# A change to a kernel

A Trainium2 kernel in raw Bass. Each change is traced through the code before it is run; then its result is given, and at the end why.

## The inputs

From the reference program:

~~~python
D_MODEL = 1024
BATCH = 1
SEQ = 128
DEPTH = 2
DEC_BATCH = 1
DEC_SEQ = 512
PAST_LEN = 128
GRID_W = 64
D_MIX = D_MODEL
D_ATTN = D_MIX // 2
D_CONV = D_MIX - D_ATTN
N_HEADS = 4
HEAD_DIM = D_ATTN // (2 * N_HEADS)
V_DIM = 2 * HEAD_DIM
CONV_W = 3
D_FF = 2816
ROPE_BASE = 10000.0
EPS = 1e-6
Q_BLOCK = 128
N_MOD = 6
D_IN = 3 * D_ATTN + 3 * D_CONV
SPLITS = (D_ATTN, 2 * D_ATTN, 3 * D_ATTN, 3 * D_ATTN + D_CONV, 3 * D_ATTN + 2 * D_CONV)
kernel_name = 'hybrid_diffattn_shortconv_dit_step'
_drawn_inputs = setup_inputs
def setup_inputs(seed: int = 0) -> dict:
    key = jax.random.key(seed)
    ks = jax.random.split(key, 24)
    f32 = jnp.float32
    nrm = lambda k, shape, s: jax.random.normal(k, shape, f32) * s
    return {
        'x_prompt': nrm(ks[0], (BATCH, SEQ, D_MODEL), 1.0),
        'x_sample': nrm(ks[1], (DEC_BATCH, DEC_SEQ, D_MODEL), 1.0),
        'cache_k': nrm(ks[2], (DEC_BATCH, DEPTH, PAST_LEN, N_HEADS, 2, HEAD_DIM), 1.0),
        'cache_v': nrm(ks[3], (DEC_BATCH, DEPTH, PAST_LEN, N_HEADS, V_DIM), 1.0),
        'c': nrm(ks[4], (DEC_BATCH, D_MODEL), 1.0),
        'c_ctx': nrm(ks[5], (D_MODEL,), 1.0),
        'w_mod': nrm(ks[6], (DEPTH, D_MODEL, N_MOD * D_MODEL), D_MODEL ** -0.5),
        'b_mod': nrm(ks[7], (DEPTH, N_MOD * D_MODEL), 0.02),
        'norm1_g': 1.0 + nrm(ks[8], (DEPTH, D_MODEL), 0.02),
        'w_in': nrm(ks[9], (DEPTH, D_MODEL, D_IN), D_MODEL ** -0.5),
        'q_norm_g': 1.0 + nrm(ks[10], (DEPTH, HEAD_DIM), 0.02),
        'k_norm_g': 1.0 + nrm(ks[11], (DEPTH, HEAD_DIM), 0.02),
        'lambda_q1': nrm(ks[12], (DEPTH, HEAD_DIM), 0.1),
        'lambda_k1': nrm(ks[13], (DEPTH, HEAD_DIM), 0.1),
        'lambda_q2': nrm(ks[14], (DEPTH, HEAD_DIM), 0.1),
        'lambda_k2': nrm(ks[15], (DEPTH, HEAD_DIM), 0.1),
        'subln_g': 1.0 + nrm(ks[16], (DEPTH, V_DIM), 0.02),
        'conv_w': nrm(ks[17], (DEPTH, CONV_W, D_CONV), CONV_W ** -0.5),
        'conv_norm_g': 1.0 + nrm(ks[18], (DEPTH, D_CONV), 0.02),
        'w_out': nrm(ks[19], (DEPTH, D_MIX, D_MODEL), D_MIX ** -0.5),
        'norm2_g': 1.0 + nrm(ks[20], (DEPTH, D_MODEL), 0.02),
        'w_up': nrm(ks[21], (DEPTH, D_MODEL, 2 * D_FF), D_MODEL ** -0.5),
        'ffn_conv_w': nrm(ks[22], (DEPTH, CONV_W, 2 * D_FF), CONV_W ** -0.5),
        'w_down': nrm(ks[23], (DEPTH, D_FF, D_MODEL), D_FF ** -0.5),
    }
def setup_inputs(seed=0):
    import zlib
    import numpy as np
    out = dict(_drawn_inputs(seed))
    spreads = {}
    factors = {'norm1_g': 2.932,
     'q_norm_g': 8.0,
     'lambda_q1': 3.171,
     'lambda_q2': 4.166,
     'lambda_k2': 5.615,
     'subln_g': 6.35,
     'conv_norm_g': 5.401,
     'norm2_g': 3.163}
    for name, (base, spread) in spreads.items():
        noise = np.random.default_rng([zlib.crc32(name.encode()), seed]).standard_normal(out[name].shape)
        drawn = base * np.exp(spread * noise) if base else spread * noise
        out[name] = __import__('jax').numpy.asarray(drawn.astype(out[name].dtype))
    for name, factor in factors.items():
        out[name] = (out[name] * factor).astype(out[name].dtype)
    return out
~~~

## The kernel

This version passes the check below. Parts that the changes do not touch are left out, as marked.

~~~python
import math
from contextlib import ExitStack
import concourse.bass as bass
import numpy as np
from concourse import mybir
F32 = mybir.dt.float32
F32R = mybir.dt.float32r
ALU = mybir.AluOpType
ACT = mybir.ActivationFunctionType
AX = mybir.AxisListType
ds = bass.ds
P = 128
D = 1024
KT = D // P
DEPTH = 2
# ... lines 16 to 27 left out
NT = len(TOK_TILES)
# ... lines 29 to 32 left out
B_RMS = [(5, 6), (5, 6), (3, 4)]
B_SUM, C_SUM = 6, 400
# ... lines 35 to 46 left out
CHUNKS = [6, 6, 5, 5]
# ... lines 48 to 62 left out
LAST = DEPTH - 1
POOL_FULL = 2
GAP_A = [10] * LAST + [6]
def load_order(l):
    order = []
    for n in range(2, N_SPLIT):
# ... lines 69 to 73 left out
        elif l < LAST and n >= O_U + 2:
            order.append(("pair", n - O_U + 4))
    if l < LAST:
# ... lines 77 to 79 left out
def pair_home(l, h):
    if h == GAP_A[l] + 1:
        return "x"
    return "t" if h >= 6 and h % 2 == 0 else "p"
def pair_landed(l, h):
    homes = [(i, j) for i in range(DEPTH) for j in range(2, GAP_A[i] + 2) if pair_home(i, j) == pair_home(l, h)]
# ... lines 86 to 97 left out
def down_banks(c, m):
    last = bank_set(s_gates(c)[-1])
    other = BANKS[1 - last][0:2]
    return [other, (2, 5), BANKS[last][0:2]][m % 3]
# ... lines 102 to 123 left out
HALVES = 24
N_SMALL = 8
N_ROWS = 10
YT_BANKS = [6, 7, 0, 1, 3, 4, 2, 5, 6, 7]
YT_EARLY = 3
YT_WAITS = {0: 4, 2: 6, 4: 7, NT: KT}
OT_BANKS = [2, 3, 4, 0, 1]
MOD_BANK = 7
PRE_SLOT = {0: 0, 4: 2, 1: 1, 5: 3, 2: 4, 6: 5, 3: 6, 7: 7}
def mod_bank(l, h):
    return 2 if l is not None and h == GAP_A[l] + 1 else MOD_BANK
def sum_bank(l, h):
    return 4 if l and h == 1 else mod_bank(l, h)
LAM_INIT = [0.8 - 0.6 * math.exp(-0.3 * i) for i in range(DEPTH)]
def hybrid_step(nc, x_prompt, x_sample, cache_k, cache_v, c_sample, c_ctx, w_mod, b_mod, norm1_g, w_in, q_norm_g,
# ... lines 139 to 141 left out
    with ctx:
        def sb(name, shape, dt=F32, scope=None):
            return (scope or ctx).enter_context(nc.sbuf_tensor(name, shape, dt))
        def sem(name):
            return ctx.enter_context(nc.semaphore(name))
# ... lines 147 to 151 left out
        w_hi = sb("w_hi", [P, 2, SLOT], F32R)
        w_lo = sb("w_lo", [P, 2, SLOT], F32R)
        rms5 = sb("rms5", [P, NT])
# ... lines 155 to 161 stand in the diff
        junk = sb("junk", [P, VD])
        rope = sb("rope", [P, 2, 4, HD])
        vecs = sb("vecs", [P, DEPTH, V_N])
# ... lines 165 to 249 left out
        ps = ctx.enter_context(nc.psum_tensor("ps", [P, 8, 512], F32))
# ... lines 251 to 278 left out
                                                       sem("setup_read"))
        lam_ready, lam_exp, cT_ready = sem("lam_ready"), sem("lam_exp"), sem("cT_ready")
        xT_full, xT_read = sem("xT_full"), sem("xT_read")
# ... lines 282 to 288 stand in the diff
                             "qkT_full", "qkT_read", "v_ready"))
        nk_out = sem("nk_out")
        conv_full, cg_read, xb_read = sem("conv_full"), sem("cg_read"), sem("xb_read")
# ... lines 292 to 294 left out
        orms_ready, on_ready, oT_full, oT_hi, oT_read, mix_ready = (
            sem(s) for s in ("orms_ready", "on_ready", "oT_full", "oT_hi", "oT_read", "mix_ready"))
# ... lines 297 to 332 left out
        def _(sp):
            def load(b, src, t0, tiles, cols, width):
                hf = tiles // 2
                dst = raw[:, b, 0:tiles * width].rearrange("p (t n) -> p t n", n=width)
                for s in range(2):
                    sp.dma_start(dst[:, s * hf:(s + 1) * hf, :],
                                 src[:, ds(t0 + s * hf, hf), ds(cols, width)]).then_inc(raw_full[b], 16)
# ... lines 340 to 344 left out
            sp.dma_start(ident[:, :], ident_in).then_inc(id_in, 16)
# ... lines 346 to 369 left out
            for l in range(DEPTH):
# ... lines 371 to 487 left out
                def down_block(c, q):
                    last = s_gates(c)[-1]
                    if q == 0:
                        sp.wait_ge(up_lo[1], su(l, last) + 1)
                        for b in (2, 4):
                            sp.wait_ge(sum_full[b], summed(l, last))
                        sp.wait_ge(sum5_ready, su(l, last) + 1)
                    elif q == 1:
                        sp.wait_ge(up_lo[3], su(l, last) + 1)
# ... lines 497 to 506 left out
                if l < LAST:
# ... lines 508 to 519 left out
        def _(pool):
# ... lines 521 to 534 left out
            for l in range(DEPTH):
# ... lines 536 to 547 left out
                def add_block(dst, src, which):
                    pool.dma_start(raw_f[:, BLK * dst:BLK * (dst + 1)], raw_f[:, BLK * src:BLK * (src + 1)],
                                   accum_op=ALU.add).then_inc(sum_full[which], 16)
                def first_sum(g):
                    a22, b = a22_block(g), s1_block(g)
                    pool.wait_ge(blk_full[a22], loaded(l, g, a22))
# ... lines 554 to 560 stand in the diff
                    pool.wait_ge(xr_ready, KT * l + k + 1)
                    part = hfull[:, k, C_PROMPT:C_PROMPT + SEQ]
                    nc.gpsimd.tensor_scalar(part, part, gain[:, k, 0:1], modv[:, 3, k, 0:1], ALU.mult, ALU.add
                                            ).then_inc(hp_ready, 1)
                first_sum(FIRST)
                for g in S_GATES:
# ... lines 567 to 575 left out
                    nc.gpsimd.tensor_tensor(b5, b5, b2, ALU.add).then_inc(sum5_ready, 1)
# ... lines 577 to 589 left out
        def _(pe):
            mm = nc.tensor.matmul
            homes = {"p": (mod_p, modp_full), "t": (mod_t, modt_full), "x": (mod_x, modx_full)}
            def gemm(out, b, kt, width, col, mov_hi, mov_lo):
                wh = w_hi[:, b, 0:kt * width].rearrange("p (t n) -> p t n", n=width)
                wl = w_lo[:, b, 0:kt * width].rearrange("p (t n) -> p t n", n=width)
                for k in range(kt):
                    mm(out, wh[:, k, col:col + P], mov_hi(k), start=k == 0, stop=False)
                    mm(out, wh[:, k, col:col + P], mov_lo(k), start=False, stop=False)
                    ins = mm(out, wl[:, k, col:col + P], mov_hi(k), start=False, stop=k == kt - 1)
                return ins
            def mod_sum(l, h, u, b):
                if b in homes:
                    buf, full = homes[b]
                    pe.wait_ge(full, pair_landed(l, h))
                    wu = buf[:, u, :].rearrange("p (t n) -> p t n", n=UC)
                    if b != "x" and u == 0:
                        pe.wait_ge(mod_ready, MOD_LAYER_G * l + h + MOD_PRE_G)
                elif b == "q":
                    pe.wait_ge(modq_full[2 * h + u], 16 * (l + 1))
                    wu = mod_q[:, 2 * h + u, :].rearrange("p (t n) -> p t n", n=UC)
                    if u == 0 and not (l and h):
                        pe.wait_ge(mod_ready, MOD_LAYER_G * l + h + MOD_PRE_G)
                else:
                    if h and u == 0:
                        pe.wait_ge(mod_ready, h)
                    pe.wait_ge(pre_full[h + 4 * u], 32)
                    wu = pre_unit(h + 4 * u).rearrange("p (t n) -> p t n", n=UC)
                for part in range(2):
                    for q in range(4):
                        k = 4 * part + q
                        ins = mm(ps[QUAD * q:QUAD * (q + 1), sum_bank(l, h), u * UC:(u + 1) * UC], cT[:, k, :],
                                 wu[:, k, :], start=part == 0, stop=part == 1)
                ins.then_inc(mod_used, 1)
            def mod_turn(l, h):
                if l is None:
                    pe.wait_ge(row_read, h + 1)
                else:
                    pe.wait_ge(row_read, MOD_LAYER_G * l + h + (MOD_PRE_G + 1))
                if l and h == 1:
                    pe.wait_ge(mod_ready, MOD_LAYER_G * l + MOD_PRE_G + 1)
                for t in range(4):
                    ins = nc.tensor.transpose(ps[:, mod_bank(l, h), t * P:(t + 1) * P],
                                              mod_row[:, t * P:(t + 1) * P], ident[:, :])
                ins.then_inc(modT_full, 1)
# ... lines 635 to 640 stand in the diff
                        pe.wait_ge(sq_ready, 16 * l + KT * (1 + which // 2))
                    for t in range(NT):
                        c0 = C_SUM + NT * last + t
                        ins = mm(ps[:, B_SUM, c0:c0 + 1], part[:, TOK_TILES[t]:TOK_TILES[t] + P], ones[:, 0:1],
                                 start=True, stop=True)
                ins.then_inc(stat_full, 1)
            def spread(l, which, t0=0, t1=NT):
# ... lines 648 to 657 stand in the diff
            pe.sem_inc(unit_done[1], 1)
            pe.sem_inc(stat_full, 1)
            def turn_out(j):
# ... lines 661 to 665 left out
                for s in range(4):
                    ins = nc.tensor.transpose(ps[:, YT_BANKS[j], s * P:(s + 1) * P],
                                              x[:, 4 * kh + s, TOK_TILES[t]:TOK_TILES[t] + P], ident[:, :])
                ins.then_inc(yT_full, 1)
            def pre_sum(h):
                for u in range(2):
                    mod_sum(None, h, u, None)
            def x_sample(ks):
                for k in ks:
# ... lines 675 to 677 left out
                    for t in range(4):
                        ins = nc.tensor.transpose(ps[:, bank, t * P:(t + 1) * P], xin[:, 1 + t, k * P:(k + 1) * P],
                                                  ident[:, :])
                    ins.then_inc(xT_full, 1)
            def idle_products(n):
                for _ in range(n):
                    mm(ps[:, 6, 0:P], ones[:, :], ones[:, :], start=True, stop=True)
# ... lines 685 to 688 left out
            for j in range(2):
                for t in range(4):
                    ins = nc.tensor.transpose(ps[:, j, t * P:(t + 1) * P],
                                              xin[:, 0, (4 * j + t) * P:(4 * j + t + 1) * P], ident[:, :])
# ... lines 693 to 697 left out
            nc.tensor.transpose(ps[:, 7, 0:P], crow[:, :], ident[:, :]).then_inc(setup_full, 1)
# ... lines 699 to 704 left out
            for l in range(DEPTH):
                for r in range(3):
                    ins = nc.tensor.transpose(ps[:, 5 + l, r * P:(r + 1) * P], vrow[:, l, r, :], ident[:, :])
                ins.then_inc(setup_full, 1)
            pe.wait_ge(xT_read, 2 + 5)
            mm(ps[:, 1, 0:256], ones[0:1, :], brow[0:1, 512:768], start=True, stop=True)
            mm(ps[:, 0, :], ones[0:1, :], brow[0:1, 0:512], start=True, stop=True).then_inc(setup_full, 1)
# ... lines 712 to 718 left out
            for l in range(DEPTH):
# ... lines 720 to 840 left out
                def qk_scores(i):
# ... lines 842 to 846 left out
                    if t == 0:
                        for s in range(2):
                            ins = mm(scores[:, s * N_KEY:s * N_KEY + SEQ],
# ... lines 850 to 855 left out
                    for j, parts in enumerate((((512, N_KEY), (384, N_KEY)), ((0, 512), (0, 384)))):
                        for n, (ql, kl) in enumerate(((0, 0), (0, 1), (1, 0))):
                            for s, (a, e) in enumerate(parts):
                                if s and j and n == 0:
                                    pe.wait_ge(bank3_first, (ROUNDS - NH) * l + (hd * (NT - 1) + t))
                                ins = mm(scores[:, s * N_KEY + a:s * N_KEY + e],
# ... lines 862 to 868 left out
                def transposes(i):
# ... lines 870 to 872 left out
                    for j in range(len(key_tiles(i))):
                        ins = nc.tensor.transpose(probsT[:, j * P:(j + 1) * P], probs[:, i % 2, 0, j * P:(j + 1) * P],
                                                  ident[:, :])
                    ins.then_inc(aT_full, 1)
                def pv(i):
# ... lines 878 to 883 left out
                    for j, kt in enumerate(tiles):
                        ins = mm(ps[:, 7, 0:VD], aT[:, j * P:(j + 1) * P], v[:, kt, hd * VD:(hd + 1) * VD],
# ... lines 886 to 889 left out
                for i in range(HALVES):
                    conv_half(i)
                    if i == 0:
                        mod_turn(l, 5)
# ... lines 894 to 896 left out
                    if 2 <= i < ROUNDS + 2:
                        pv(i - 2)
                    if 1 <= i < ROUNDS + 1:
# ... lines 900 to 911 stand in the diff
                                  for half in (w_hi, w_lo))
                        out = ps[:, 2 * j + h, 0:HALF]
                        for k in range(k0, k1):
                            if n == 0 and j == 0 and k >= 4:
                                pe.wait_ge(mix_ready, MIXN * l + (4 * h + k - 3))
                            hh, hl = (part[:, k, h * HALF:(h + 1) * HALF] for part in (h_hi, h_lo))
                            mm(out, wh[:, k, :], hh, start=k == 0, stop=False)
                            mm(out, wh[:, k, :], hl, start=False, stop=False)
                            ins = mm(out, wl[:, k, :], hh, start=False, stop=k == KT - 1)
                        if k1 == KT and h:
                            ins.then_inc(unit_done[b] if j else out_full, 1)
                    if n == 0:
                        pe.wait_ge(x_ready, 16 * l + 8)
                        pe.wait_ge(oT_read, NT * l + 3)
                        chain(1, 0, 0, 4)
                        spread(l, 1)
                        pe.wait_ge(oT_read, NT * l + NT)
                        chain(1, 1, 0, 4)
                        chain(0, 0, 0, 4)
                        chain(0, 1, 0, 4)
                        for h in range(2):
                            chain(0, h, 4)
                            chain(1, h, 4)
                    else:
                        for j in range(2):
                            pe.wait_ge(x_ready, 16 * l + (2 * n + j + 7))
                            chain(j, 0)
                            if l < LAST:
                                if n == 1 and j == 0:
                                    pair_sum(6)
                                elif n > 1 and j == 0:
# ... lines 943 to 948 stand in the diff
                                    mod_turn(l, 6)
                                elif n == 1:
                                    pair_sum(7)
                pe.wait_ge(o_read, ROUNDS * l + ROUNDS)
# ... lines 953 to 962 stand in the diff
                    mod_sum(l, GAP_A[l] + 1, u, "x")
                def gate_tile(g, k):
                    wh, wl = (half[:, g, :].rearrange("p (s t n) -> p s t n", s=2, n=P) for half in (w_hi, w_lo))
                    for s in range(2):
                        for h in range(2):
                            out = ps[:, B_GATE[g][s][h], 0:HALF]
                            hh, hl = (half[:, k % KH, (B21 if k >= KH else B11) + h, :] for half in (hc_hi, hc_lo))
                            mm(out, wh[:, s, k, :], hh, start=k == 0, stop=False)
                            mm(out, wh[:, s, k, :], hl, start=False, stop=False)
                            ins = mm(out, wl[:, s, k, :], hh, start=False, stop=k == KT - 1)
                    return ins
                pe.wait_ge(split_full[0], usable(l, G_U))
                for k in range(KT):
                    pe.wait_ge(h2_ready, KT * l + k + 1)
                    ins = gate_tile(0, k)
                    if k == 1:
                        mod_turn(l, GAP_A[l])
                    elif k == 4:
                        mod_turn(l, GAP_A[l] + 1)
                ins.then_inc(unit_done[0], 1)
                pe.wait_ge(split_full[1], usable(l, G_U + 1))
                pe.wait_ge(mod_ready, MOD_LAYER_G * l + (MOD_PRE_G + GAP_A[l] + 2))
# ... lines 985 to 987 left out
                def product(b, part, bank, first):
                    out = ps[:, bank, 0:HALF]
                    hh, hl, slot = (hc_hi, hc_lo, part) if part < T1 else (ht_hi, ht_lo, part - T1)
                    for k in range(KH):
                        c0 = BLK * b + P * k
                        mm(out, whi_f[:, c0:c0 + P], hh[:, k, slot, :], start=first and k == 0, stop=False,
                           skip_group_check=not first)
                        mm(out, whi_f[:, c0:c0 + P], hl[:, k, slot, :], start=False, stop=False,
                           skip_group_check=not first)
                        ins = mm(out, wlo_f[:, c0:c0 + P], hh[:, k, slot, :], start=False, stop=k == KH - 1,
# ... lines 998 to 1083 left out
        def _(act):
# ... lines 1085 to 1123 left out
            def rms_of(l, which, scale):
                act.wait_ge(sum_ready, 3 * l + (1 + which))
                A(rms5[:, :], rms5[:, :], ACT.Sqrt, bias=eps[:, :], scale=scale).then_inc(rms_ready, 1)
# ... lines 1127 to 1146 left out
            for l in range(DEPTH):
# ... lines 1148 to 1191 left out
                def item(p, t):
# ... lines 1193 to 1197 left out
                    A(sq[:, 0:D_ATTN], ps[:, t, :], ACT.Square).then_inc(qsq_ready, 1)
# ... lines 1199 to 1209 left out
                for p in range(3):
# ... lines 1211 to 1217 left out
                    for t in range(2 if p == 0 else 0, NT):
# ... lines 1219 to 1226 left out
                        if p < 2:
                            item(p, t)
                            continue
# ... lines 1230 to 1241 left out
                for i in range(HALVES):
# ... lines 1243 to 1276 left out
                    if 2 <= i < ROUNDS + 2:
                        if r == ROUNDS - 1:
                            act.drain()
                            A(ssq_o[:, :], ssq_o[:, :], ACT.Sqrt, bias=eps[:, :], scale=1.0 / VD
                              ).then_inc(orms_ready, 1)
                for t in range(NT):
                    c0 = TOK_TILES[t]
# ... lines 1284 to 1290 stand in the diff
                    for k in range(4):
                        act.wait_ge(tmp_ready, NORMED * l + (NORM1 + 4 * h + k + 1))
                        for c0, n, hf, p0, s in PIECES:
                            if hf == h:
                                ins = A(h_hi[:, 4 + k, c0:c0 + n], tmp_h[:, k, p0:p0 + n], ACT.Copy)
                        ins.then_inc(hh_ready, 1)
                def square(k, i=None):
                    act.wait_ge(x_ready, at(16 * l + (KT + k + 1), i, 2))
                    kx = at(k % KT * T, i, 2 * T)
                    A(sq[:, :], xf[:, ds(kx, T)] if i is not None else xf[:, kx:kx + T], ACT.Square
                      ).then_inc(sq_ready, 1)
                for n in range(4):
                    square(2 * n)
                    if l < LAST:
# ... lines 1305 to 1323 left out
                for k in range(KT):
                    h_full(k)
                    h_high(k)
                    if k == 4:
                        act.wait_ge(modT_full, MOD_LAYER_G * l + (MOD_PRE_G + GAP_A[l] + 1))
                        rows(l, GAP_A[l] + 1)
# ... lines 1330 to 1420 left out
                for c in range(len(CHUNKS)):
# ... lines 1422 to 1451 left out
                    last = CH0[c] + CHUNKS[c] - 1
# ... lines 1453 to 1484 left out
        def _(dve):
            V = nc.vector
            def first_post(h):
                dve.wait_ge(modT_full, h + 1)
                turned = ps[:, MOD_BANK, :].rearrange("p (v t q m) -> p v t m q", v=2, q=4, m=QUAD)
                for vec in range(2):
                    V.tensor_reduce(modv[:, vec, 2 * h:2 * h + 2, :], turned[:, vec, :, 0:2, :], axis=AX.X, op=ALU.add)
                dve.drain()
                bias = vecs[:, 0, V_BMOD:V_BMOD + 2 * KT].rearrange("p (v k) -> p v k", v=2)
                V.tensor_tensor(modv[:, 0:2, 2 * h:2 * h + 2, :], modv[:, 0:2, 2 * h:2 * h + 2, :],
                                bias[:, :, 2 * h:2 * h + 2].unsqueeze(3).broadcast_to([P, 2, 2, 2]), ALU.add
                                ).then_inc(mod_ready, 1)
            def mod_post(l, h):
                dve.wait_ge(modT_full, MOD_LAYER_G * l + (MOD_PRE_G + h + 1))
                vec = (h // 2 + 2) % NMOD
                c0 = vec * KT + 4 * (h % 2)
                if h < 8:
                    bias = vecs[:, l, V_BMOD + c0:V_BMOD + c0 + 4]
                else:
                    bias = vecs[:, l + 1, V_BMOD + c0:V_BMOD + c0 + 4]
                half = modv[:, vec, 4 * (h % 2):4 * (h % 2) + 4, :]
                V.tensor_reduce(half, ps[:, mod_bank(l, h), :].rearrange("p (t q m) -> p t m q", q=4, m=QUAD)[
                    :, :, 0:2, :], axis=AX.X, op=ALU.add)
                dve.drain()
                V.tensor_tensor(half, half, bias.unsqueeze(2).broadcast_to([P, 4, 2]), ALU.add
                                ).then_inc(mod_ready, 1)
            V.memset(crow[:, :], 0.0)
            V.memset(ones[:, :], 1.0)
            dve.drain()
# ... lines 1514 to 1518 left out
            dve.drain()
# ... lines 1520 to 1530 left out
            for k in range(KT):
                dve.wait_ge(xT_full, k + 3)
                V.tensor_copy(x[:, k, C_SAMPLE:C_SAMPLE + DEC], ps[:, (2 + k) % 5, :]).then_inc(xT_read, 1)
                if k == 2:
# ... lines 1535 to 1537 left out
                    dve.drain()
                    dve.sem_inc(cT_ready, 1)
                elif k == KT - 2:
                    dve.wait_ge(halves_ready, 1)
                    V.tensor_tensor(rms5[:, :], rms5[:, :], rms5b[:, :], ALU.add).then_inc(sum_ready, 1)
            dve.wait_ge(setup_full, 2)
            V.tensor_copy(vecs[:, 0, :], ps[:, 5, 0:V_N])
# ... lines 1545 to 1558 stand in the diff
                dve.wait_ge(hi_done[b], at(l * SPLIT_SLOT + (n // 2 + 1), i))
                V.tensor_tensor(w_lo[:, b, 0:size], raw[:, b, 0:size], w_hi[:, b, 0:size].bitcast(F32),
                                ALU.subtract).then_inc(split_full[b], 1)
            dve.wait_ge(rows_copied, 1)
            for l in range(DEPTH):
                V.tensor_scalar(vecs[:, l, V_SUB:V_SUB + 1], vecs[:, l, V_SUB:V_SUB + 1], 1.0 - LAM_INIT[l], None,
                                ALU.mult)
            lv = lamb[:, :, :, :].rearrange("p (a c) l n -> p a c (l n)", c=2)
            V.tensor_tensor(lamp[:, :, :, :].rearrange("p a l n -> p a (l n)"), lv[:, :, 0, :], lv[:, :, 1, :],
                            ALU.mult)
            dve.drain()
            V.tensor_reduce(lam_s[:, :], lamp[:, :, :, :].rearrange("p a l n -> p (a l) n"), axis=AX.X, op=ALU.add
# ... lines 1571 to 1577 left out
            for l in range(DEPTH):
                def split_lo(n, i=None, size=SLOT):
                    split_lo_of(l, n, i, size)
                def gains(vec, gain_col, k0=0, k1=KT):
                    V.scalar_tensor_tensor(out=gain[:, k0:k1, :], in0=modv[:, vec + 1, k0:k1, :], scalar=1.0,
                                           in1=vecs[:, l, gain_col + k0:gain_col + k1].unsqueeze(2).broadcast_to(
                                               [P, k1 - k0, 2]), op0=ALU.add, op1=ALU.mult)
                def reciprocals(which):
                    reciprocals_of(l, which)
# ... lines 1587 to 1591 left out
                def norm_pair(k0):
                    def scaled(i, pieces):
                        for c0, n, h, p0, s in pieces:
                            ins = V.scalar_tensor_tensor(
                                out=hn[:, i % 4, c0:c0 + n], in0=x[:, i, c0:c0 + n], scalar=gain[:, i, s:s + 1],
                                in1=ps[:, B_RMS[0][h], p0:p0 + n], op0=ALU.mult, op1=ALU.mult)
                        ins.then_inc(tmp_ready, 1)
                    def low(k, s):
                        c0, n = ((C_PROMPT, SEQ), (C_SAMPLE, DEC))[s]
                        dve.wait_ge(hh_ready, 2 * k + s + 1)
                        V.scalar_tensor_tensor(
                            out=h_lo[:, k, c0:c0 + n], in0=hn[:, k % 4, c0:c0 + n], scalar=modv[:, 0, k, s:s + 1],
                            in1=h_hi[:, k, c0:c0 + n].bitcast(F32), op0=ALU.add, op1=ALU.subtract
                            ).then_inc(h_ready, 1)
                    if k0 == 0:
                        dve.wait_ge(rb_full, NT)
# ... lines 1608 to 1617 left out
                    dve.drain()
                def norm_tiles(k0, k1):
                    dve.wait_ge(rb_full, 3 * NT * l + NT)
                    for i in range(k0, k1 + 1):
# ... lines 1622 to 1630 left out
                        if i >= k0 + 1:
                            k = i - 1
                            for s, (c0, n) in enumerate(((C_PROMPT, SEQ), (C_SAMPLE, DEC))):
                                dve.wait_ge(hh_ready, NORMED * l + 2 * k + s + 1)
                                V.scalar_tensor_tensor(
                                    out=h_lo[:, k, c0:c0 + n], in0=hn[:, k % 4, c0:c0 + n],
                                    scalar=modv[:, 0, k, s:s + 1], in1=h_hi[:, k, c0:c0 + n].bitcast(F32),
                                    op0=ALU.add, op1=ALU.subtract).then_inc(h_ready, 1)
                    dve.drain()
# ... lines 1640 to 1652 left out
                def clear_pads():
# ... lines 1654 to 1656 left out
                    dve.drain()
                if l:
                    clear_pads()
                    gains(0, V_N1)
                    dve.drain()
# ... lines 1662 to 1667 left out
                else:
                    for k in range(0, KT, 2):
                        if k:
                            first_post(k // 2)
                        dve.drain()
                        gains(0, V_N1, k, k + 2)
                        dve.drain()
# ... lines 1675 to 1682 left out
                    dve.drain()
# ... lines 1684 to 1694 left out
                for p in range(3):
# ... lines 1696 to 1698 left out
                    for t in range(NT if p < 2 else 0):
# ... lines 1700 to 1712 left out
                        dve.drain()
                        V.tensor_tensor(groups(q), groups(q),
                                        st8[:, n % 2, :].unsqueeze(2).broadcast_to([P, 8, HD]), ALU.mult)
                        dve.drain()
# ... lines 1717 to 1731 left out
                        dve.drain()
                        V.tensor_tensor(qn[:, t, :], rt[:, 0, :], rt[:, 1, :], ALU.add).then_inc(qk_ready, 1)
# ... lines 1734 to 1741 left out
                for i in range(HALVES):
                    unit, tile, h = i // 4, (i % 4) // 2, i % 2
                    pair, kind = divmod(unit, 3)
                    if 1 <= i < ROUNDS + 1:
# ... lines 1746 to 1748 left out
                        V.reciprocal(rec[:, r, :], sums[:, r, :])
                        dve.drain()
                        V.tensor_tensor(rec[:, r, 1:2], rec[:, r, 1:2], neglam[:, l:l + 1], ALU.mult)
                        V.tensor_scalar(probs[:, r, 0, 0:w], probs[:, r, 0, 0:w], rec[:, r, 0:1], None, ALU.mult)
                        dve.drain()
                        V.scalar_tensor_tensor(out=probs[:, r, 0, 0:w], in0=probs[:, r, 1, 0:w],
                                               scalar=rec[:, r, 1:2], in1=probs[:, r, 0, 0:w], op0=ALU.mult,
                                               op1=ALU.add).then_inc(a_ready, 1)
                    if i == ROUNDS + 2:
                        dve.wait_ge(orms_ready, l + 1)
                        V.reciprocal(ssq_o[:, :], ssq_o[:, :])
                        dve.drain()
                        V.tensor_tensor(o[:, :, :], o[:, :, :],
                                        ssq_o[:, :].unsqueeze(2).broadcast_to([P, ROUNDS, VD]),
                                        ALU.mult).then_inc(on_ready, 1)
# ... lines 1764 to 1770 left out
                    if kind == 1:
                        dve.wait_ge(cg_read, 8 * l + (4 * pair + i % 4 + 1))
                        V.tensor_tensor(z[:, cols], ps[:, h, 0:HALF], z[:, cols], ALU.mult).then_inc(xb_read, 1)
                    elif kind == 2:
                        k = 2 * pair + tile
                        V.tensor_tensor(y[:, k, cols], ps[:, h, 0:HALF], tap[:, tile, cols], ALU.mult
                                        ).then_inc(xb_read, 1)
                    if i < ROUNDS:
                        w = P if i % NT == 0 else N_KEY
                        dve.wait_ge(qk_full, ROUNDS * l + (i + 1))
                        V.reduce_max(mx[:, i % 2, :],
                                     scores[:, 0:2 * N_KEY].rearrange("p (s n) -> p s n", s=2)[:, :, 0:w], AX.X)
                        dve.drain()
                        V.tensor_scalar(nbias[:, i % 2, :], mx[:, i % 2, :], -SCALE, None, ALU.mult
# ... lines 1785 to 1789 left out
                    if kind == 1 and h:
# ... lines 1791 to 1793 left out
                        dve.drain()
                        V.tensor_scalar(tap[:, tile, :], z, cw(1), None, ALU.mult)
                        for j, off in ((0, 0), (2, 2)):
                            dve.drain()
                            V.scalar_tensor_tensor(out=tap[:, tile, 1:T - 1], in0=z[:, off:off + T - 2],
                                                   scalar=cw(j), in1=tap[:, tile, 1:T - 1], op0=ALU.mult, op1=ALU.add)
                        dve.drain()
                    elif kind == 2 and h:
                        dve.drain()
# ... lines 1803 to 1815 stand in the diff
                    V.scalar_tensor_tensor(out=h_lo[:, 0:4, c0:c0 + P],
                                           in0=ps[:, OT_BANKS[t], :].rearrange("p (s n) -> p s n", n=P),
# ... lines 1818 to 1824 stand in the diff
                    dve.wait_ge(rb_full, 3 * NT * l + (NT + (NT if h else 3)))
                    segs = [(c0, n, p0) for c0, n, hf, p0, s in PIECES if hf == h]
                    for i in range(4 + LAG):
                        if i < 4:
                            for c0, n, p0 in segs:
                                ins = V.scalar_tensor_tensor(out=tmp_h[:, i, p0:p0 + n], in0=y[:, i, c0:c0 + n],
                                                             scalar=vecs[:, l, V_CNG + i:V_CNG + i + 1],
                                                             in1=ps[:, B_RMS[1][h], p0:p0 + n],
                                                             op0=ALU.mult, op1=ALU.mult)
                            ins.then_inc(tmp_ready, 1)
                        if i >= LAG:
                            k = i - LAG
                            dve.wait_ge(hh_ready, NORMED * l + (NORM1 + 4 * h + k + 1))
                            for c0, n, p0 in segs:
                                ins = V.tensor_tensor(h_lo[:, 4 + k, c0:c0 + n], tmp_h[:, k, p0:p0 + n],
                                                      h_hi[:, 4 + k, c0:c0 + n].bitcast(F32), ALU.subtract)
                            ins.then_inc(mix_ready, 1)
                    dve.drain()
                def add_to_x(banks, vec, k, i, signal):
                    for c0, n, h, p0, s in PIECES:
# ... lines 1845 to 1848 left out
                        ins = V.scalar_tensor_tensor(out=xs, in0=ps[:, banks[h], p0:p0 + n], scalar=gate, in1=xs,
                                                     op0=ALU.mult, op1=ALU.add)
                    ins.then_inc(signal, 1)
                def add_square(k, i, last):
                    dve.wait_ge(sq_ready, at(16 * l + (KT + k + 1), i, 2))
                    ins = V.tensor_tensor(ssq[:, :], ssq[:, :], sq[:, :], ALU.add)
                    if last:
                        ins.then_inc(ssq_ready, 1)
                    else:
                        dve.drain()
                V.memset(ssq[:, :], 0.0)
                for k in range(KT):
                    n = O_U + k // 2
                    if k % 2:
                        dve.wait_ge(unit_done[n % 2], done(l, n))
                    else:
                        dve.wait_ge(out_full, 4 * l + (k // 2 + 1))
# ... lines 1866 to 1877 stand in the diff
                gains(3, V_N2)
                reciprocals(2)
                dve.wait_ge(rb_full, 3 * NT * l + 3 * NT)
                b0, b1 = B_RMS[2]
                for i in range(KT + 2):
                    if i < KT:
                        V.tensor_tensor(hfv[:, i, :, :], x[:, i, :].rearrange("p (h n) -> p h n", h=2),
                                        ps[:, b0:b1 + 1, 0:HALF], ALU.mult).then_inc(xr_ready, 1)
                    if i == 2:
                        dve.wait_ge(mod_used, MOD_LAYER * l + (MOD_PRE + 2 * GAP_A[l] + 2))
                        V.tensor_copy(mod_row[:, :], ps[:, mod_bank(l, GAP_A[l]), :]).then_inc(row_read, 1)
                    if i == 5:
                        mod_post(l, GAP_A[l])
# ... lines 1891 to 1897 left out
                mod_post(l, GAP_A[l] + 1)
# ... lines 1899 to 1903 left out
                def taps(g, s, j):
                    w = V_FFN + j * V_FT + s * (V_FT // 2) + g
                    u = ub_held if g == HELD else ub
                    return V.scalar_tensor_tensor(out=cen[:, s, 1:T - 1], in0=u[:, s, j:j + T - 2],
                                                  scalar=vecs[:, l, w:w + 1], in1=cen[:, s, 1:T - 1], op0=ALU.mult,
                                                  op1=ALU.add)
# ... lines 1910 to 1917 left out
                def gate_mult(g):
# ... lines 1919 to 1921 left out
                    V.tensor_tensor(gt[:, :], cen[:, 0, :], cen[:, 1, :], ALU.mult).then_inc(gm_ready, 1)
# ... lines 1923 to 1966 left out
                dve.drain()
# ... lines 1968 to 1979 left out
                for c in range(len(CHUNKS)):
# ... lines 1981 to 2014 left out
                    last = CH0[c] + CHUNKS[c] - 1
# ... lines 2016 to 2063 left out
    both = np.stack([np.cos(ang), np.sin(ang) * sign]).astype(np.float32)
# ... lines 2065 to 2087 left out
~~~

## The check

Each version is built for the chip and then run in the instruction-level simulator with its race detector on. The run must end, and the outputs must be finite and agree with the reference within bounds. A version can fail by a data race, a semaphore race, a deadlock, NaN or inf, wrong values, a read of memory that it has not written, or a refusal by the build. The simulator fills memory that was never written with NaN and refuses most reads of bytes that still belong to an earlier tile.

## Change 1, to the kernel above

~~~diff
--- before.py
+++ after.py
@@ -155,7 +155,6 @@
         rms5b = sb("rms5b", [P, NT])
         ssq = sb("ssq", [P, T])
         sq = sb("sq", [P, T])
-        diag = sq
         tmp = sb("tmp", [P, 2, T])
         ident = sb("ident", [P, P])
         ones = sb("ones", [P, P])
@@ -282,7 +281,7 @@
         x_ready, sq_ready, ssq_ready = sem("x_ready"), sem("sq_ready"), sem("ssq_ready")
         stat_full, rms_ready = sem("stat_full"), sem("rms_ready")
         sum_ready = sem("sum_ready")
-        diag_ready, rb_full = sem("diag_ready"), sem("rb_full")
+        recip_ready, rb_full = sem("recip_ready"), sem("rb_full")
         tmp_ready, hh_ready, h_ready = sem("tmp_ready"), sem("hh_ready"), sem("h_ready")
         qkv_full, qkv_read, qsq_ready, qsum_ready, qrms_ready, qk_ready, qkT_full, qkT_read, v_ready = (
             sem(s) for s in ("qkv_full", "qkv_read", "qsq_ready", "qsum_ready", "qrms_ready", "qk_ready",
@@ -554,7 +553,7 @@
                     pool.wait_ge(blk_full[b], loaded(l, g, b))
                     add_block(b, a22, 1)
                 pool.wait_ge(hi_done[1], l * SPLIT_SLOT + (G_U + 1) // 2 + 1)
-                pool.wait_ge(diag_ready, 3 * NT * (l + 1))
+                pool.wait_ge(recip_ready, 3 * (l + 1))
                 nc.gpsimd.tensor_tensor(w_lo[:, 1, :], raw[:, 1, :], w_hi[:, 1, :].bitcast(F32), ALU.subtract
                                         ).then_inc(split_full[1], 1)
                 for k in range(POOL_FULL, KT):
@@ -635,6 +634,8 @@
             def stat(l, which, between=None):
                 pe.wait_ge(ssq_ready, 3 * l + (1 + which))
                 for last, part in enumerate((ssq, sq)):
+                    if last and which == 1:
+                        break
                     if last and between:
                         between()
                     if last and which != 1:
@@ -648,10 +649,10 @@
                 for t, off, n, h, p0 in TILE_CUTS:
                     if not t0 <= t < t1:
                         continue
-                    if off == 0:
-                        pe.wait_ge(diag_ready, 3 * NT * l + (NT * which + t + 1))
-                    ins = mm(ps[:, B_RMS[which][h], p0:p0 + n], ones[:, :], diag[:, t * P + off:t * P + off + n],
-                             start=True, stop=True)
+                    if t == t0 and off == 0:
+                        pe.wait_ge(recip_ready, 3 * l + (which + 1))
+                    ins = mm(ps[:, B_RMS[which][h], p0:p0 + n], rms5[:, t:t + 1].broadcast_to([P, P]),
+                             ident[:, off:off + n], start=True, stop=True)
                     if off + n == P:
                         ins.then_inc(rb_full, 1)
             pe.sem_inc(unit_done[0], 1)
@@ -900,12 +901,11 @@
                         transposes(i - 1)
                 pe.wait_ge(on_ready, l + 1)
                 for t in range(NT):
-                    if t == 3:
-                        stat(l, 1)
                     for hd in range(NH):
                         ins = nc.tensor.transpose(ps[:, OT_BANKS[t], hd * P:(hd + 1) * P], o[:, hd * NT + t, :],
                                                   ident[:, :])
                     ins.then_inc(oT_full, 1)
+                stat(l, 1)
                 def out_unit(n, b):
                     def chain(j, h, k0=0, k1=KT):
                         wh, wl = (half[:, b, :].rearrange("p (t n) -> p t n", n=UC)[:, :, j * P:(j + 1) * P]
@@ -943,6 +943,11 @@
                                     mod_turn(l, n + 5)
                                 elif n > 1:
                                     pair_sum(n + 6)
+                            if l < LAST and n == 3 and j == 1:
+                                chain(1, 1, 0, 4)
+                                mod_turn(l, 9)
+                                chain(1, 1, 4)
+                                continue
                             chain(j, 1)
                             if l < LAST:
                                 if n == 1 and j == 0:
@@ -953,10 +958,8 @@
                 for n in range(4):
                     pe.wait_ge(split_full[n % 2], usable(l, O_U + n))
                     out_unit(n, n % 2)
-                if l < LAST:
-                    mod_turn(l, 9)
+                mod_sum(l, GAP_A[l], 0, "t")
                 stat(l, 2)
-                mod_sum(l, GAP_A[l], 0, "t")
                 spread(l, 2)
                 mod_sum(l, GAP_A[l], 1, "t")
                 for u in range(2):
@@ -1284,7 +1287,7 @@
                     act.wait_ge(oT_full, NT * l + (t + 1))
                     A(h_hi[:, 0:4, c0:c0 + P], ps[:, OT_BANKS[t], :].rearrange("p (s n) -> p s n", n=P), ACT.Copy,
                       scale=vecs[:, l, V_SUB:V_SUB + 1]).then_inc(oT_hi, 1)
-                    if t == 2:
+                    if t == NT - 1:
                         rms(1, 1.0 / D_CONV)
                 split_hi(C_U + 7)
                 for h in range(2):
@@ -1545,14 +1548,14 @@
             def reciprocals_of(l, which):
                 if l or which:
                     dve.wait_ge(stat_full, 3 * l + (1 + which))
-                    V.tensor_reduce(rms5[:, :], ps[:, B_SUM, C_SUM:C_SUM + 2 * NT].rearrange(
-                        "p (a t) -> p t a", a=2), axis=AX.X, op=ALU.add).then_inc(sum_ready, 1)
+                    if which == 1:
+                        V.tensor_copy(rms5[:, :], ps[:, B_SUM, C_SUM:C_SUM + NT]).then_inc(sum_ready, 1)
+                    else:
+                        V.tensor_reduce(rms5[:, :], ps[:, B_SUM, C_SUM:C_SUM + 2 * NT].rearrange(
+                            "p (a t) -> p t a", a=2), axis=AX.X, op=ALU.add).then_inc(sum_ready, 1)
                 dve.wait_ge(rms_ready, 3 * l + (1 + which))
-                V.reciprocal(rms5[:, :], rms5[:, :])
+                V.reciprocal(rms5[:, :], rms5[:, :]).then_inc(recip_ready, 1)
                 dve.drain()
-                for t in range(NT):
-                    V.tensor_scalar(diag[:, t * P:(t + 1) * P], ident[:, :], rms5[:, t:t + 1], None, ALU.mult
-                                    ).then_inc(diag_ready, 1)
             reciprocals_of(0, 0)
             def split_lo_of(l, n, i=None, size=SLOT):
                 b = n % 2
@@ -1803,13 +1806,12 @@
                         if k == 0:
                             V.tensor_tensor(ssq[:, :], y[:, k, :], y[:, k, :], ALU.mult)
                         else:
-                            ins = V.tensor_tensor(sq[:, :], y[:, k, :], y[:, k, :], ALU.mult)
+                            V.tensor_tensor(sq[:, :], y[:, k, :], y[:, k, :], ALU.mult)
+                            dve.drain()
+                            ins = V.tensor_tensor(ssq[:, :], ssq[:, :], sq[:, :], ALU.add)
                             if k == 3:
                                 ins.then_inc(ssq_ready, 1)
                             dve.drain()
-                            if k < 3:
-                                V.tensor_tensor(ssq[:, :], ssq[:, :], sq[:, :], ALU.add)
-                                dve.drain()
                 for t in range(NT):
                     c0 = TOK_TILES[t]
                     dve.wait_ge(oT_hi, NT * l + (t + 1))
@@ -1818,7 +1820,7 @@
                                            scalar=vecs[:, l, V_SUB:V_SUB + 1],
                                            in1=h_hi[:, 0:4, c0:c0 + P].bitcast(F32),
                                            op0=ALU.mult, op1=ALU.subtract).then_inc(oT_read, 1)
-                    if t == 2:
+                    if t == NT - 1:
                         reciprocals(1)
                 split_lo(C_U + 7)
                 for h in range(2):
@@ -1866,12 +1868,12 @@
                     add_to_x((2 * (k % 2), 2 * (k % 2) + 1), 2, k, None, x_ready)
                     if k < KT - 1:
                         add_square(k, None, k == KT - 2)
+                    if k == KT - 2 and l < LAST:
+                        mod_post(l, 9)
                     if k % 2 and k < KT - 1:
                         if l < LAST:
                             mod_post(l, 6 + k // 2)
                         split_lo(n + 2)
-                if l < LAST:
-                    mod_post(l, 9)
                 dve.drain()
                 V.memset(ps[:, B_RMS[2][0], 0:130:129], 0.0)
                 V.memset(ps[:, B_RMS[2][1], 320:322], 0.0)
~~~

### Trace

1. Hunks in order.
- Alias `diag = sq` is removed.
- Semaphore `diag_ready` becomes `recip_ready`.
- Pool now waits for `3 * (l + 1)`.
- `stat`: for `which == 1` only `ssq` is summed (bank 6, columns 400 to 404).
- `spread`: the stationary operand is a broadcast `rms5` column and the moving operand is `ident`.
- PE after attention: `stat(l, 1)` moves from before turn t = 3 to after all five turns.
- `out_unit`: at n = 3, j = 1 the chain in bank 3 is cut to hold `mod_turn(l, 9)`.
- After the units: `mod_turn(l, 9)` is gone and `mod_sum(l, GAP_A[l], 0, "t")` precedes `stat(l, 2)`.
- ACT and DVE: `rms(1, ...)` and `reciprocals(1)` move from t = 2 to t = NT - 1.
- `reciprocals_of`: copy for which = 1, increment on the reciprocal, no diagonal tiles.
- Conv squares: the fourth square is now added into `ssq`.
- `mod_post(l, 9)` moves to k = 6.

2. Does the new `spread` give the same numbers? A matmul computes `lhsT.T @ rhs`. With `lhsT[k, m] = rms5[k, t]` and `rhs[k, n] = ident[k, off + n]`, the sum over k is `rms5[off + n, t]` in every output row. The old form summed `diag` columns against ones, with the same result. The stationary operand is 128 x 128 fp32 in SBUF, and its zero step lies in the free dimension. Nothing on the Trainium skill's page on TensorE excludes that for fp32.

3. Counts of `recip_ready`: one per call, three calls per layer. (0,0) gives 1, (0,1) gives 2, (0,2) gives 3, (1,0) gives 4. `spread` waits for `3 * l + (which + 1)`: 1, 2, 3, 4. Pool waits for 3 and 6, the calls with which = 2. All agree.

4. Can `rms5` be overwritten while `spread` still reads it? Its next writer is the copy or reduce in `reciprocals_of`, behind `dve.wait_ge(stat_full, ...)`. That increment sits on a PE matmul issued after the spread. The Trainium skill's TensorE page says MATMULs complete in program order. Closed, for (0,0) to (0,1), (0,1) to (0,2), and across layers.

5. Conv squares. k = 0 writes `ssq`. For k = 1, 2, 3 the code writes `sq`, drains, adds into `ssq`, and at k = 3 the add carries `ssq_ready`. `stat` with which = 1 breaks at `last == 1`, so `ins` is the t = 4 product over `ssq`, and DVE copies columns 400 to 404. The sum is complete and each column read has been written. Closed.

6. Moved `stat(l, 1)`: what did its old place order? Its first line is `pe.wait_ge(ssq_ready, 3 * l + (1 + which))`, that is 3l + 2. DVE gives that increment only at k = 3 of the conv squares, at the end of its trip i = 23. Before the change PE met this wait between turn t = 2 and turn t = 3. The banks are `OT_BANKS = [2, 3, 4, 0, 1]`, so the wait stood just before the first write of bank 0.

7. Who uses banks 0 and 1 until then? DVE reads conv results there: `V.tensor_tensor(y[:, k, cols], ps[:, h, 0:HALF], tap[:, tile, cols], ALU.mult).then_inc(xb_read, 1)`. By `unit, tile, h = i // 4, (i % 4) // 2, i % 2`:
- i = 22: unit 5, pair 1, kind 2, tile 1, h = 0, read of bank 0.
- i = 23: the same unit, h = 1, read of bank 1, for k = 3.

8. Does `on_ready` cover those reads? ROUNDS = NH * NT = 4 * 5 = 20, so `if i == ROUNDS + 2` holds at i = 22. In that DVE trip the `on_ready` increment stands before the `kind == 2` branch. DVE's queue is FIFO, so the increment may come before the bank 0 read of the same trip, and before the bank 1 read of i = 23.

9. PE after the change, at l = 0: `pe.wait_ge(on_ready, 1)`; turns t = 0, 1, 2 into banks 2, 3, 4; then t = 3 writes `ps[:, 0, 0:512]` and t = 4 writes `ps[:, 1, 0:512]`. No wait is printed inside the t loop. Could the loop before it have waited for these DVE reads? `conv_half(23)` is itself the producer of what DVE reads at i = 23, so its own entry wait can cover bank 1 only up to the i = 21 reader. The remaining printed PE work of that loop body is guarded by `i == 0`, `i < ROUNDS + 2` or `i < ROUNDS + 1`, and is off. The body of `conv_half` and a few loop lines are left out, but the printed stretch from `on_ready` to the turns holds no `xb_read` or `ssq_ready` wait.

10. Is there an indirect order? ACT waits for `oT_full`, and PE does not wait for ACT within the turns. DVE's `oT_read` is waited for only in `out_unit`. So the PE writes of banks 0 and 1 are unordered with the last conv reads. The bytes overlap too: columns 0 to 511 against 0 to HALF. The Trainium skill's PSUM page says a TensorE write and a VectorE read on one bank and quadrant at once are a collision, and that such accesses must be ordered by semaphore. The suspicion stands.

11. Moved `rms` and `reciprocals`: PE finishes its turns, then `stat` waits for `ssq_ready`, which DVE gives before its own t loop. ACT reaches t = 4 on `oT_full`, DVE on `oT_hi`. The chain `stat_full`, `sum_ready`, `rms_ready`, `recip_ready` then has no cycle. `chain(1, 0, 0, 4)` needs only `oT_read` of 3.

12. `mod_turn(l, 9)` at n = 3, j = 1: `pair_sum(9)` comes before it. The chain lives in bank 3 and the turn in bank 7, so the cut sum keeps its bits, and `start` is true only at k = 0. DVE at k = 6 needs `out_full` from j = 0, already issued, then waits for the turn. PE's turn needs the row copy of pair 9. The ACT lines after `square(2 * n)` that should hold it are left out; placed there, at n = 3, the copy comes behind the x_ready wait for k = 6 and needs the sum of `pair_sum(9)`, which PE has already issued. No cycle shows.

13. `mod_sum(l, GAP_A[l], 0, "t")` before `stat(l, 2)`: at l = 0 it needs `mod_ready` through pair 9, given by DVE at k = 6, and uses bank 7, while stat uses bank 6. The load's own conditions are left out. Pool's wait on `recip_ready` still follows `stat_full`, hence PE's last read of slot 1.

14. Weighing. One fault is found, in steps 6 to 10, and it exists already at l = 0. The old early `stat(l, 1)` carried the only visible wait that kept turns t = 3 and t = 4 off banks 0 and 1 until DVE's last conv reads ended. A race detector should report PE's transposes against DVE's reads. Wrong values could follow, but the missing order is met first. The arithmetic, the counts and the other moves look sound.

Verdict before the run: it fails with a data race (chance of passing: 6 in 100).

### Result

The version failed with a data race.

~~~text
PsumBankConflict: PSUM bank conflict (core 0): PE WRITE(ps) and the earlier DVE READ(ps) both use PSUM bank 0, partitions 0-31, and nothing orders them: the earlier instruction is DVE instruction #351 and engine PE is only synchronized with DVE instructions through #350.
Prior Instruction I-16086 : DVE TensorTensor wait:S[conv_full]>=18 out=[dt.float32@y_set+1932:[[2576, 128], [1, 322]]] in=[dt.float32@ps_set:[[4096, 128], [1, 322]], dt.float32@tmp_set+644:[[1288, 128], [1, 322]]] op=AluOpType.mult  update:S[xb_read]++1
Current Instruction I-3366 :  PE Matmult out=[dt.float32@ps_set:[[4096, 128], [1, 128]]] in=[dt.float32@ident_set:[[128, 128], [1, 128]], dt.float32@o_set+384:[[2560, 128], [1, 128]]] start_tensor_calc=True stop_tensor_calc=True is_transpose=True tile_size=(128, 128) tile_position=(0, 0) 
~~~

## Trying a fix

Steps 6 to 10 found it: PE Matmult I-3366 is turn t = 3 writing bank 0, and DVE #351 is the i = 22 conv read. PE's synchronization stops at #350. The wait for `ssq_ready` at 3l + 2 must return before t = 3; it also covers bank 1.

~~~diff
--- before.py
+++ after.py
@@ -902,4 +902,6 @@
                 pe.wait_ge(on_ready, l + 1)
                 for t in range(NT):
+                    if t == 3:
+                        pe.wait_ge(ssq_ready, 3 * l + 2)
                     for hd in range(NH):
                         ins = nc.tensor.transpose(ps[:, OT_BANKS[t], hd * P:(hd + 1) * P], o[:, hd * NT + t, :],
~~~

DVE gives `ssq_ready` 3l + 2 after its i = 22 and i = 23 products have read banks 0 and 1, so both turns become ordered. DVE reaches that increment without needing turns 3 or 4, as it did in the old order, so no cycle is added. The later wait in `stat` counts the same value. A second fault could still hide in the cut chain or the earlier `mod_sum`, whose ACT and load lines are left out, but the printed counts agree. Chance of passing: 85 in 100.

The patched version passed the check.

The run confirms that the wait closes the reported conflict and that no second fault showed; the patched version was not run on a chip. The patch cures the fault. Turn t = 3 waits for more than its bank needs: bank 0 needs only the i = 22 read, yet the wait covers the i = 23 read, as it did before the change, and the square sum too. The forecast's worry about left-out ACT and load lines did not come true.

## Why change 1 failed

The deciding rule is the one on the Trainium skill's PSUM page: two engines on one bank and quadrant need a semaphore between them, with the increment on the earlier access itself or on work ordered after it. The page records collisions with wrong reads, so a chip is exposed when the accesses overlap; not run. The bytes are shared too, so without the wait the turn could also replace conv results that DVE has not yet read. Before the change, the wait inside `stat(l, 1)`, met before t = 3, protected both turns.

The trace in hindsight. Steps 6 to 9 decided it. Step 11 is false in "needs only `oT_read` of 3": the code also has `pe.wait_ge(x_ready, 16 * l + 8)` and the `split_full` wait before `chain(1, 0, 0, 4)`. This does not alter the finding. The result settles that no left-out wait orders the t = 3 turn after the i = 22 read. The matching bank 1 pair, t = 4 against i = 23, is not named by the message. Step 9 inferred the entry wait of `conv_half(23)` from left-out lines, and steps 12 and 13 rested partly on left-out ACT and load lines. The patched version keeps all of change 1 and adds one wait, so its simulator pass supports the closings of steps 12 and 13.

To carry over. When a block holding a semaphore wait is moved past other instructions, list the accesses of other engines that the wait had ordered before those instructions. For each one that touches the same bytes or the same PSUM bank and quadrant, check that a remaining wait is signalled by that access itself or by work ordered after it.
